# A change to a kernel

A Trainium2 kernel in Tile for eight cores. Each change is traced through the code before it is run; then its result is given, and at the end why.

## The inputs

From the reference program:

~~~python
D_MODEL = 1024
BATCH = 1
SEQ = 1024
DEPTH = 1
CHUNK = 64
N_MEM = 256
MEM_HEADS = 4
MEM_HEAD_DIM = D_MODEL // MEM_HEADS
MIX_WIDTH = D_MODEL
HG_WIDTH = MIX_WIDTH // 2
HG_HEADS = 4
HG_HEAD_DIM = HG_WIDTH // HG_HEADS
SB_WIDTH = MIX_WIDTH - HG_WIDTH
SB_HEADS = 8
SB_HEAD_DIM = SB_WIDTH // SB_HEADS
SB_BLOCK = 128
D_FF = 2816
IN_COLS = 4 * HG_WIDTH + 3 * SB_WIDTH
EPS = 1e-6
kernel_name = "hybrid_hgrn2_stickbreaking_macaron_layer"
_drawn_inputs = setup_float32
def setup_float32(seed: int = 0) -> dict:
    key = jax.random.key(0)
    ks = jax.random.split(key, 24)
    f32 = jnp.float32
    def w(k, shape, fan_in, gain=1.0):
        return (jax.random.normal(k, shape, f32) * (gain * fan_in ** -0.5)).astype(f32)
    def norm_gain(k, shape):
        return (1.0 + 0.02 * jax.random.normal(k, shape, f32)).astype(f32)
    return {
        "x": jax.random.normal(ks[0], (BATCH, SEQ, D_MODEL), f32),
        "mem": jax.random.normal(ks[1], (BATCH, N_MEM, D_MODEL), f32),
        "ffn1_norm": norm_gain(ks[2], (DEPTH, D_MODEL)),
        "ffn1_w_gu": w(ks[3], (DEPTH, D_MODEL, 2 * D_FF), D_MODEL),
        "ffn1_w_down": w(ks[4], (DEPTH, D_FF, D_MODEL), D_FF),
        "mix_norm": norm_gain(ks[5], (DEPTH, D_MODEL)),
        "w_in": w(ks[6], (DEPTH, D_MODEL, IN_COLS), D_MODEL),
        "hg_lb_raw": (0.5 * jax.random.normal(ks[7], (DEPTH + 1, HG_WIDTH), f32)).astype(f32),
        "hg_gnorm": norm_gain(ks[8], (DEPTH, HG_WIDTH)),
        "sb_gnorm": norm_gain(ks[9], (DEPTH, SB_WIDTH)),
        "w_out": w(ks[10], (DEPTH, MIX_WIDTH, D_MODEL), MIX_WIDTH),
        "mem_q_norm": norm_gain(ks[11], (DEPTH, D_MODEL)),
        "mem_kv_norm": norm_gain(ks[12], (DEPTH, D_MODEL)),
        "mem_w_q": w(ks[13], (DEPTH, D_MODEL, D_MODEL), D_MODEL),
        "mem_w_kv": w(ks[14], (DEPTH, D_MODEL, 2 * D_MODEL), D_MODEL),
        "mem_w_o": w(ks[15], (DEPTH, D_MODEL, D_MODEL), D_MODEL),
        "ffn2_norm": norm_gain(ks[16], (DEPTH, D_MODEL)),
        "ffn2_w_gu": w(ks[17], (DEPTH, D_MODEL, 2 * D_FF), D_MODEL),
        "ffn2_w_down": w(ks[18], (DEPTH, D_FF, D_MODEL), D_FF),
        "final_norm": norm_gain(ks[19], (D_MODEL,)),
    }
def setup_float32(seed=0):
    import zlib
    import numpy as np
    out = dict(_drawn_inputs(seed))
    spreads = {}
    factors = {'ffn1_norm': 5.357,
     'mix_norm': 2.816,
     'hg_gnorm': 8.0,
     'sb_gnorm': 14.311,
     'mem_q_norm': 8.0,
     'mem_kv_norm': 8.0,
     'ffn2_norm': 8.0,
     'final_norm': 8.052}
    for name, (base, spread) in spreads.items():
        noise = np.random.default_rng([zlib.crc32(name.encode()), seed]).standard_normal(out[name].shape)
        drawn = base * np.exp(spread * noise) if base else spread * noise
        out[name] = __import__('jax').numpy.asarray(drawn.astype(out[name].dtype))
    for name, factor in factors.items():
        out[name] = (out[name] * factor).astype(out[name].dtype)
    return out
def setup_inputs():
    return {k: jnp.asarray(v).astype(jnp.bfloat16) for k, v in setup_float32(0).items()}
~~~

## The kernel

This version passes the check below. Parts that the changes do not touch are left out, as marked.

~~~python
from concourse import mybir
import concourse.bass as bass
from concourse.masks import make_identity
BF = mybir.dt.bfloat16
F32 = mybir.dt.float32
H = mybir.dt.float16
A = mybir.ActivationFunctionType
ALU = mybir.AluOpType
AX = mybir.AxisListType
ET = mybir.EngineType
ALL = [list(range(8))]
EPS = 1e-6
RC = 63488
R2 = RC + 15872
R3 = R2 + 49152
E0 = 33792
IN_FLIGHT = 4
def input_shard_spec():
    return {"hg_lb_raw": (None, ("core_a", "core_b"))}
def kernel(tc, ins, outs):
    nc = tc.nc
    with (
        tc.sbuf_pool(name="P", bufs=1) as P,
        tc.sbuf_pool(name="R", bufs=1) as R,
        tc.psum_pool(name="PSA", bufs=2) as PSA,
        tc.psum_pool(name="PSM", bufs=4) as PSM,
        tc.psum_pool(name="PST", bufs=2) as PST,
        tc.manual_schedule(engines={ET.Pool, ET.SP, ET.Activation, ET.DVE, ET.PE}),
    ):
        body(tc, nc, ins, outs[0], P, R, PSA, PSM, PST)
def body(tc, nc, ins, out, P, R, PSA, PSM, PST):
    V, S, G, T = nc.vector, nc.scalar, nc.gpsimd, nc.tensor
    pid = nc.sync.partition_id()
    flight = []
    def rt(shape, dt, off, name):
        return R.tile(shape, dt, name=name, offset=off)
    def mm():
        return PSM.tile([128, 512], F32, name="mm")
    def acc():
        return PSA.tile([128, 512], F32, name="acc")
    def trp(dt=H):
        return PST.tile([128, 8, 128], dt, name="tr")
    def after(a, b):
        tc.add_manual_dep(a.ins, b.ins.name,
                          mybir.DependencyInfo(mybir.DependencyClass.Sync, mybir.DependencyReason.DATA),
                          reason="bounded queue")
    def load(o, i):
        ins_ = nc.sync.dma_start(out=o, in_=i)
        if len(flight) >= IN_FLIGHT + 4:
            after(ins_, flight[-IN_FLIGHT])
        flight.append(ins_)
        return ins_
    def copy(eng, o, i):
        if eng is S:
            S.activation(o, i, A.Copy)
        else:
            eng.tensor_copy(o, i)
    def bc(ap, n):
        return ap.unsqueeze(2).to_broadcast([ap.shape[0], ap.shape[1], n])
    def mid_bc(ap, n, m):
        return ap.unsqueeze(1).to_broadcast([ap.shape[0], n, m])
    def bcast(cc, dst, src, sem, kind="rearrange", pattern="R p S f -> S p R f"):
        cc.remote_dma_broadcast_einops(dst[0:src.shape[0]], src[:], remote_sem=sem, **{kind: pattern})
    r1 = rt([128, 8, 256], H, RC, "r1")
    r2 = rt([128, 8, 96], H, RC + 4096, "r2")
    qT = rt([128, 8, 128], H, RC + 5632, "qT")
    kT = rt([128, 8, 128], H, RC + 7680, "kT")
    vr = rt([128, 8, 64], H, RC + 9728, "vr")
    fr = rt([128, 8, 128], H, RC + 10752, "fr")
    qr = rt([128, 8, 128], H, RC + 12800, "qr")
    ir = rt([128, 8, 64], H, RC + 14848, "ir")
    kva = P.tile([128, 8, 512], H, name="kva")
    osr = P.tile([128, 8, 64], H, name="osr")
    ohr = P.tile([128, 8, 64], H, name="ohr")
    for t_ in (qT, kT):
        G.memset(t_[64:128, :, :], 0.0)
    x3 = ins["x"][0].rearrange("(t p) c -> t p c", p=128)
    xs = [rt([128, 1024], BF, 2048 * t, f"x{t}") for t in range(8)]
    wg1 = rt([128, 8, 704], BF, 32768, "wg1")
    wg1h = wg1[:].bitcast(H)
    wgv = ins["ffn1_w_gu"][0].rearrange("(k p) (two c) -> p k two c", p=128, two=2)
    vrow = rt([46, 128], BF, 55808, "vrow")
    load(xs[0][:], x3[0])
    S.dma_start(out=vrow[0:8, :], in_=ins["ffn1_norm"][0].rearrange("(k p) -> k p", p=128))
    S.preload_act_table_set("silu_and_others")
    for i, n in enumerate(("mix_norm", "mem_q_norm", "mem_kv_norm", "ffn2_norm")):
        S.dma_start(out=vrow[8 * i + 8:8 * i + 16, :], in_=ins[n][0].rearrange("(k p) -> k p", p=128))
    S.dma_start(out=vrow[40:44, :], in_=ins["sb_gnorm"][0].rearrange("(k p) -> k p", p=128))
    S.dma_start(out=vrow[44:46, :], in_=ins["hg_lb_raw"][:, :])
    for kh in range(2):
        ks = slice(4 * kh, 4 * kh + 4)
        for two in range(2):
            load(wg1[:, ks, 256 * two:256 * two + 256], wgv[:, ks, two, bass.ds(pid * 256, 256)])
    for t in range(1, 8):
        load(xs[t][:], x3[t])
    for two in range(2):
        load(wg1[:, :, 512 + 96 * two:608 + 96 * two], wgv[:, :, two, bass.ds(pid * 96 + 2048, 96)])
    zer = P.tile([128, 128], BF, name="zer")
    V.memset(zer[:], 0.0)
    warm = P.tile([128, 512], BF, name="hT")
    V.memset(warm[:], 0.0)
    def keep_warm(n, rhs):
        ps = mm()
        for _ in range(n):
            T.matmul(ps[:], zer[:], rhs, start=True, stop=True)
    keep_warm(7, warm[:])
    ident = P.tile([128, 128], BF, name="ident")
    make_identity(nc, ident[:])
    ident_h = P.tile([128, 128], H, name="ident_h")
    V.tensor_copy(ident_h[:], ident[:])
    ident2 = P.tile([128, 128], BF, name="ident2")
    V.tensor_scalar(ident2[:], ident[:], 2.0, None, op0=ALU.mult)
    onesf = P.tile([128, 128], F32, name="onesf")
    V.memset(onesf[:], 1.0)
    epst = P.tile([128, 1], F32, name="epst")
    V.memset(epst[:], EPS)
    mhalf = P.tile([128, 8], F32, name="mhalf")
    V.memset(mhalf[:], -0.5)
    def pow_rstd(dst):
        V.tensor_scalar(dst, dst, 1.0 / 1024, EPS, op0=ALU.mult, op1=ALU.add)
        G.tensor_tensor(dst, dst, mhalf[:, 0:dst.shape[1]], op=ALU.pow)
    vps = trp(BF)
    T.transpose(vps[:, 0, 0:8], vrow[0:8, :], ident[0:8, 0:8])
    vt0 = P.tile([128, 8], F32, name="vt0")
    V.tensor_copy(vt0[:], vps[:, 0, 0:8])
    cc1 = tc.collective(replica_groups=ALL,
                        shared_outs=[t[:] for t in (r1, r2, kva, fr, vr, qr, ir, ohr, osr)] + [qT[0:64], kT[0:64]], sems=9)
    with cc1 as cc:
        s_r1, s_r2, s_kv, s_f, s_sb, s_q, s_iv, s_oh, s_os = cc.sems
        ss1 = P.tile([128, 8], F32, name="ss1")
        sqj = P.tile([128, 1024], BF, name="sqj")
        a1 = rt([128, 8, 256], H, 44032, "a1")
        a2 = rt([128, 8, 96], H, 48128, "a2")
        sil = P.tile([128, 512], H, name="sil")
        xT = []
        def prep(t):
            S.activation(sqj[:], xs[t][:], A.Square, accum_out=ss1[:, t:t + 1])
            xt = rt([128, 8, 128], BF, 16384 + 2048 * t, f"xT{t}")
            ps = trp(BF)
            for k in range(8):
                T.transpose(ps[:, k, :], xs[t][:, k * 128:(k + 1) * 128], ident[:])
            copy(V, xt[:], ps[:])
            xT.append(xt)
            if t:
                pow_rstd(ss1[:, t:t + 1])
        def gate_mm(t, c0, w, between=None):
            ps = mm()
            for k in range(8):
                if k == 4 and between is not None:
                    between()
                T.matmul(ps[:, 0:2 * w], xT[t][:, k, :], wg1h[:, k, c0:c0 + 2 * w], start=(k == 0), stop=(k == 7))
            so = (t % 2) * 256
            S.activation(sil[:, so:so + w], ps[:, 0:w], A.Silu, scale=ss1[:, t:t + 1])
            return ps
        def gate_mul(t, ps, a, w):
            so = (t % 2) * 256
            V.scalar_tensor_tensor(a[:, t, :], ps[:, w:2 * w], ss1[:, t:t + 1], sil[:, so:so + w],
                                   op0=ALU.mult, op1=ALU.mult)
# ... lines 159 to 164 left out
        mT = [P.tile([128, 8, 128], H, name="xr0"), P.tile([128, 8, 128], H, name="mT1")]
# ... lines 166 to 181 left out
        for i, (n, c0) in enumerate((("f", 512), ("sq", 2048), ("sk", 2560), ("q", 0), ("i", 1024), ("sv", 3072), ("g", 1536))):
            w = rt([128, 8, 512], BF, R3 + 8192 * i, f"win_{n}")
            for half in range(4):
                ks = slice(2 * half, 2 * half + 2)
                load(w[:, ks, :], winv[:, ks, c0:c0 + 512])
            wg_in[n] = w
        ssm = P.tile([128, 2], F32, name="ssm")
        def mem_T(t):
            ps = trp()
            for k in range(8):
                T.transpose(ps[:, k, :], memh[:, t, k * 128:(k + 1) * 128], ident_h[:])
            V.tensor_tensor(mT[t][:], ps[:], bc(vt[:, 24:32], 128), op=ALU.mult)
        for t in range(8):
            ps = gate_mm(t, 0, 256, (lambda: prep(1)) if t == 0 else None)
            if t + 2 < 8:
                prep(t + 2)
            gate_mul(t, ps, a1, 256)
            if t == 2:
                trii = P.tile([128, 128], H, name="trii")
                G.memset(trii[:], 1.0)
                G.affine_select(out=trii[:], in_=trii[:], compare_op=ALU.is_ge, fill=0.0, base=0,
                                pattern=[[-1, 128]], channel_multiplier=1)
                mstr = P.tile([128, 128], H, name="mstr")
                G.memset(mstr[:], 1.0)
                G.affine_select(out=mstr[:], in_=mstr[:], compare_op=ALU.is_gt, fill=0.0, base=0,
                                pattern=[[1, 128]], channel_multiplier=-1)
                mincl = P.tile([128, 128], H, name="mincl")
                G.memset(mincl[:], 1.0)
                G.affine_select(out=mincl[:], in_=mincl[:], compare_op=ALU.is_ge, fill=0.0, base=0,
                                pattern=[[1, 128]], channel_multiplier=-1)
                mneg = P.tile([128, 128], BF, name="mneg")
                G.memset(mneg[:], 0.0)
                G.affine_select(out=mneg[:], in_=mneg[:], compare_op=ALU.is_gt, fill=-1e6, base=0,
                                pattern=[[1, 128]], channel_multiplier=-1)
                mpos = P.tile([128, 128], BF, name="mpos")
                G.memset(mpos[:], 0.0)
                G.affine_select(out=mpos[:], in_=mpos[:], compare_op=ALU.is_gt, fill=1e6, base=0,
                                pattern=[[1, 128]], channel_multiplier=-1)
                vps = trp(BF)
                T.transpose(vps[:, 0, 0:46], vrow[:, :], ident[0:46, 0:46])
                vt = P.tile([128, 46], F32, name="vt")
                V.tensor_copy(vt[:], vps[:, 0, 0:46])
            if t == 3:
                for k in range(8):
                    V.tensor_scalar(wg1h[:, k, 512:704], wg1[:, k, 512:704], vt0[:, k:k + 1], None, op0=ALU.mult)
        for m in range(2):
            S.activation(sqj[:], mem[:, m, :], A.Square, accum_out=ssm[:, m:m + 1])
        pow_rstd(ssm[:])
        bcast(cc, r1, a1, s_r1)
# ... lines 231 to 241 left out
        def transposes(dst, src, c0, n, eng):
            ps = trp()
            for c in range(n):
                T.transpose(ps[:, c, :], src[:, c * 128:(c + 1) * 128], ident_h[:])
            copy(eng, dst[:, c0:c0 + n, :], ps[:, 0:n, :])
        y0, y1 = acc(), acc()
        def add_in(y, h, eye, x):
            T.matmul(y[:], eye[:], x[:, h * 512:(h + 1) * 512], start=True, stop=False)
        def down(y, h, lo, hi):
            for c in range(lo, hi):
                T.matmul(y[:], aT[:, c, :], wd1[c // 2][:, c % 2, h * 512:(h + 1) * 512],
                         start=False, stop=(c == 21))
        cc.wait_inc(s_r1, 16, acquire=[r1[:]])
        transposes(aT, r1f[:, 0:1024], 0, 8, V)
        transposes(aT, r1f[:, 1024:2048], 8, 8, S)
        S.preload_act_table_set("natural_log_exp_and_others")
        lbw = P.tile([128, 8], F32, name="lbw")
# ... lines 259 to 265 left out
        down(y0, 0, 0, 16)
        cc.wait_inc(s_r2, 16, acquire=[r2[:]])
        transposes(aT, r2f[:, :], 16, 6, V)
        add_in(y1, 1, ident2, xown)
# ... lines 270 to 272 left out
        ssr = P.tile([128, 16], F32, name="ssr")
        def residual(h, y, scale, xin, xout, col):
            sl = slice(h * 512, (h + 1) * 512)
            V.scalar_tensor_tensor(xout[:, sl], y[:], scale, xin[:, sl], op0=ALU.mult, op1=ALU.add)
            S.activation(sqj[:, sl], xout[:, sl], A.Square, accum_out=ssr[:, col + h:col + h + 1])
        def rstd_of(dst, col, pool):
            V.tensor_tensor(dst, ssr[:, col:col + 1], ssr[:, col + 1:col + 2], op=ALU.add)
            if pool:
                pow_rstd(dst)
            else:
                S.activation(dst, dst, A.Ln, scale=1.0 / 1024, bias=epst[:])
                S.activation(dst, dst, A.Exp, scale=-0.5)
        def new_hT():
            return P.tile([128, 8, 128], H, name="hT")
        def residual_T(ys, scale, xout, col, g0, hT):
            V.tensor_scalar(xout[:, 0:512], ys[0][:], scale, None, op0=ALU.mult)
            S.activation(xout[:, 512:1024], ys[1][:], A.Copy, scale=scale)
            for h in range(2):
                sl = slice(h * 512, (h + 1) * 512)
                ps = trp()
                for c in range(4):
                    T.transpose(ps[:, c, :], xout[:, (4 * h + c) * 128:(4 * h + c + 1) * 128], ident_h[:])
                V.tensor_tensor(hT[:, 4 * h:4 * h + 4, :], ps[:, 0:4, :],
                                bc(vt[:, g0 + 4 * h:g0 + 4 * h + 4], 128), op=ALU.mult)
                S.activation(sqj[:, sl], xout[:, sl], A.Square, accum_out=ssr[:, col + h:col + h + 1])
        def col_proj0(w, c0, hT):
            ps = mm()
            psv = ps[:].rearrange("p (h t) -> p h t", h=4)
            for c in range(4):
                for k in range(4):
                    T.matmul(psv[:, c, :], w[:, k, c0 + c * 128:c0 + (c + 1) * 128], hT[:, k, :],
                             start=(c == 0 and k == 0), stop=False, skip_group_check=True)
            return psv
        def col_proj1(w, c0, hT, psv):
            for c in range(4):
                for k in range(4, 8):
                    T.matmul(psv[:, c, :], w[:, k, c0 + c * 128:c0 + (c + 1) * 128], hT[:, k, :],
                             start=False, stop=(k == 7), skip_group_check=True)
            return psv
        def col_proj(w, c0, hT):
            return col_proj1(w, c0, hT, col_proj0(w, c0, hT))
        x1 = P.tile([128, 1024], H, name="xr1")
# ... lines 315 to 317 left out
        rs2 = P.tile([128, 1], F32, name="rs2")
# ... lines 319 to 321 left out
        rbf = P.tile([128, 128], F32, name="rbf")
        sqs = rt([64, 8, 128], H, 34816, "sqs")
        sks = rt([64, 8, 128], H, 36864, "sks")
# ... lines 325 to 327 left out
        is_ = rt([128, 8, 64], H, 44032, "is")
        def proj_hg(psv, dst):
            for d in range(2):
                V.tensor_tensor(dst[:].rearrange("p (h d) t -> p h d t", d=2)[:, :, d, :], psv,
                                mid_bc(rbf[:], 4, 128), op=ALU.mult)
        def proj_sb(psv, dst):
            d4 = dst[:].rearrange("d (c h) t -> d c h t", h=2)
            for hh in range(2):
                p0 = slice(64 * hh, 64 * hh + 64)
                V.tensor_tensor(d4[:, :, hh, :], psv[p0], mid_bc(rbf[p0], 4, 128), op=ALU.mult)
        def proj_N(n, dst):
            ps = mm()
            for k in range(8):
                T.matmul(ps[:], h2T[:, k, :], wg_in[n][:, k, :], start=(k == 0), stop=(k == 7))
            S.activation(dst, ps[:], A.Copy, scale=rs2[:])
# ... lines 343 to 350 left out
        bcast(cc, kT, sks, s_sb)
        cc.wait_inc(s_f, 16, acquire=[fr[:]])
        e = rt([128, 1024], F32, 18432, "e")
        L1 = rt([128, 1024], F32, 22528, "L1")
        L2 = rt([128, 1024], F32, 26624, "L2")
        B = rt([128, 1024], F32, 30720, "B")
# ... lines 357 to 376 left out
        wmo = rt([128, 8, 1024], BF, R2 + 32768, "wmo")
        for w, n in ((wout, "w_out"), (wmq, "mem_w_q"), (wmo, "mem_w_o")):
            wvw = ins[n][0].rearrange("(k p) c -> p k c", p=128)
            for q in range(8):
                load(w[:, q, :], wvw[:, q, :])
        wg2 = []
        wg2v = ins["ffn2_w_gu"][0].rearrange("(k p) (two b c) -> p k two b c", p=128, two=2, b=8)
        def load_wg2(b):
            w = rt([128, 2, 8, 352], BF, R3 + 11264 * b if b < 5 else 11264 * (b - 5), f"wg2_{b}")
            for two in range(2):
                for kh in range(2):
                    load(w[:, two, 4 * kh:4 * kh + 4, :], wg2v[:, 4 * kh:4 * kh + 4, two, b, :])
            wg2.append(w)
        load_wg2(0)
        for two in range(2):
            load(wkv[:, :, two, :], wkvv[:, :, two, bass.ds(pid * 128, 128)])
        load_wg2(1)
        first = len(flight)
        for b in range(2, 5):
            load_wg2(b)
        cc.wait_inc(s_sb, 32, acquire=[qT[0:64], kT[0:64]])
        qTn = rt([128, 1024], H, 34816, "qTn")
        qTf = qT[:].rearrange("p r t -> p (r t)")
        V.tensor_tensor_scan(B[:], L2[:], L1[:], 0.0, op0=ALU.add, op1=ALU.subtract)
        Bs = B[:].rearrange("p (n t) -> p n t", t=32)
        B4 = B[:].rearrange("p (c i t) -> p c i t", c=8, i=4)
        mids = B4[:, :, :, 15]
        D = rt([128, 1024], F32, 26624, "D")
# ... lines 405 to 407 left out
        Qi = rt([128, 8, 4, 32], BF, 51200, "Qi")
        V.tensor_tensor(D[:].rearrange("p (n t) -> p n t", t=32), Bs, Bs[:, :, 15:16].to_broadcast([128, 32, 32]),
                        op=ALU.subtract)
        G.tensor_scalar(qTn[:], qTf, -0.125, None, op0=ALU.mult)
        ww = P.tile([128, 8, 4, 4], F32, name="ww")
        wwh = P.tile([128, 8, 4, 4], BF, name="wwh")
        fsc = P.tile([128, 7, 4], F32, name="fsc")
        fsh = P.tile([128, 7, 4], BF, name="fsh")
        dcy = P.tile([128, 8], F32, name="dcy")
        G.tensor_tensor(ww[:], mids.unsqueeze(3).to_broadcast([128, 8, 4, 4]),
                        mids.unsqueeze(2).to_broadcast([128, 8, 4, 4]), op=ALU.subtract)
        G.tensor_scalar(ww[:], ww[:], 0.0, None, op0=ALU.min)
        G.tensor_tensor(fsc[:], B4[:, 1:8, :, 15], B4[:, 0:7, 3, 15:16].to_broadcast([128, 7, 4]), op=ALU.subtract)
        V.memset(dcy[:, 0:1], 0.0)
        G.tensor_tensor(Lk[:], Lk[:], D[:], op=ALU.subtract)
        off = [0]
# ... lines 424 to 426 left out
        sp = rt([128, 4608], H, 0, "sp")
        sw = rt([128, 4608], H, 9216, "sw")
        S.preload_act_table_set("softplus")
        pieces = []
        for j in reversed(range(8)):
            c = 0
            n = (8 - j) * 128
            while c < n:
                w = min(512, n - c)
                pieces.append((j, c, w))
                c += w
        for j, c, w in pieces:
            ps = mm()
            o = off[j] + c
            T.matmul(ps[:, 0:w], kT[:, j, :], qTf[:, j * 128 + c:j * 128 + c + w], start=True, stop=(c > 0),
                     skip_group_check=True)
            if c == 0:
                T.matmul(ps[:, 0:128], ident[:], mneg[:], start=False, stop=True, skip_group_check=True)
            S.activation(sp[:, o:o + w], ps[:, 0:w], A.Softplus, scale=0.125)
            lo = max(c, 128)
            if lo < c + w:
                V.tensor_tensor(sp[:, off[j] + lo:o + w], sp[:, off[j] + lo:o + w],
                                sp[:, off[j + 1] + lo - 128:off[j + 1] + c + w - 128], op=ALU.add)
        S.preload_act_table_set("natural_log_exp_and_others")
        S.activation(wwh[:], ww[:], A.Exp)
        S.activation(Kb[:].rearrange("p c i t -> p (c i t)"), Lk[:], A.Exp)
        gx = rt([128, 512], H, 57856, "gx")
        psg = mm()
        for k in range(8):
            T.matmul(psg[:], h2T[:, k, :], wg_in["g"][:, k, :], start=(k == 0), stop=(k == 7))
        def hg_exps():
            S.activation(Eq[:], D[:], A.Exp)
            S.activation(fsh[:], fsc[:], A.Exp)
            S.activation(dcy[:, 1:8], fsc[:, :, 3], A.Exp)
            G.tensor_copy(dcb[:], mid_bc(dcy[:], 64, 8))
            S.activation(gx[:], psg[:], A.Copy, scale=rs2[:])
            V.tensor_scalar(ge[:], gx[:], -1.0, 44.0, op0=ALU.mult, op1=ALU.min)
        Qm4 = Qm[:].rearrange("p (c i t) -> p c i t", c=8, i=4)
        Ki = [Kb, None, None, None]
        for i, ko, eng in ((3, 53248, V), (1, 55296, G), (2, 56320, G)):
            ki = rt([128, 8, i + 1, 32], BF, ko, f"ki{i}")
# ... lines 468 to 473 left out
        At = rt([128, 8, 128], H, 23552, "At")
        oss = rt([128, 8, 64], H, 30720, "oss")
        ohs = rt([128, 8, 64], H, 31744, "ohs")
        op_ = acc()
        opv = op_[:].rearrange("p (c v) -> p c v", c=8)
        def hg_state():
            ps = trp(BF)
            for c in range(8):
                T.transpose(ps[:, c, :], Ki[3][:, c, :, :].rearrange("p i t -> p (i t)"), ident[:])
            cc.wait_inc(s_q, 16, acquire=[qr[:]])
            V.tensor_copy(KdN[:], ps[:])
            V.tensor_tensor(Qm[:], qrf, Eq[:], op=ALU.mult)
            V.tensor_tensor(Qi[:, 1:8, :, :].rearrange("p c i t -> p (c i) t"),
                            Qm4[:, 1:8, :, :].rearrange("p c i t -> p (c i) t"),
                            bc(fsh[:].rearrange("p c i -> p (c i)"), 32), op=ALU.mult)
        def hg_kv():
            cc.wait_inc(s_iv, 32, acquire=[ir[:], vr[:]])
            kvp = mm()
            kvp3 = kvp[:].rearrange("p (v c) -> p v c", c=8)
            for c in range(8):
                T.matmul(kvp3[:, :, c], KdN[:, c, :], ir[:, c, :], start=True, stop=True, skip_group_check=True)
            V.tensor_tensor_scan(Sal[:].rearrange("p v c -> p (v c)"), dcb[:].rearrange("p v c -> p (v c)"),
                                 kvp[:], 0.0, op0=ALU.mult, op1=ALU.add)
        def hg_att(g):
            ps = mm()
            psv = ps[:].rearrange("p (c t) -> p c t", c=4)
            T.matmul(ps[:], zer[:], Qm[:, 0:512], start=True, stop=False, skip_group_check=True)
            for cc_ in range(4):
                c = 4 * g + cc_
                for i in range(4):
                    n = 32 * (i + 1)
                    T.matmul(psv[0:n, cc_, 32 * i:32 * i + 32],
                             Ki[i][:, c, 0:i + 1, :].rearrange("p i t -> p (i t)"), Qm4[:, c, i, :],
                             start=False, stop=(cc_ == 3 and i == 3), skip_group_check=True)
            V.tensor_tensor(At[:, 4 * g:4 * g + 4, :], psv, mid_bc(mincl[:], 4, 128), op=ALU.mult)
        def hg_out():
            for c in range(8):
                T.matmul(opv[:, c, :], At[:, c, :], ir[:, c, :], start=True, stop=(c == 0))
                if c:
                    T.matmul(opv[:, c, :], Qi[:, c, :, :].rearrange("p i t -> p (i t)"), Sal[:, :, c - 1],
                             start=False, stop=True)
            V.tensor_copy(ohs[:].rearrange("p c v -> p (c v)"), op_[:])
            bcast(cc, ohr, ohs, s_oh)
        ops = acc()
        def sb_weights(j, c, w):
            ps = mm()
            o = off[j] + c
            T.matmul(ps[:, 0:w], kT[:, j, :], qTn[:, j * 128 + c:j * 128 + c + w], start=True, stop=False,
                     skip_group_check=True)
            if c == 0:
                T.matmul(ps[:, 0:128], ident[:], mpos[:], start=False, stop=False, skip_group_check=True)
            lo = max(c, 128)
            if lo < c + w:
                T.matmul(ps[:, lo - c:w], mstr[:], sp[:, off[j + 1] + lo - 128:off[j + 1] + c + w - 128],
                         start=False, stop=False, skip_group_check=True)
            T.matmul(ps[:, 0:w], trii[:], sp[:, o:o + w], start=False, stop=True, skip_group_check=True)
            S.activation(sw[:, o:o + w], ps[:, 0:w], A.Exp, scale=-1.0)
        def sb_values(j):
            for i in range(j, 8):
                o = off[j] + (i - j) * 128
                T.matmul(ops[:, i * 64:(i + 1) * 64], sw[:, o:o + 128], vr[:, j, :], start=(j == 7), stop=(j == 0),
                         skip_group_check=True)
        ge = rt([128, 512], F32, 59904, "ge")
        gs = rt([128, 512], H, 61952, "gs")
        def gate(n):
            if n == 0:
                S.activation(ge[:], ge[:], A.Exp)
            elif n == 1:
                S.activation(ge[:], ge[:], A.Ln, bias=1.0)
            else:
                S.activation(gs[:], ge[:], A.Exp, scale=-1.0)
                V.tensor_tensor(gx[:], gx[:], ghg[:], op=ALU.mult)
                V.tensor_tensor(gx[:], gx[:], gs[:], op=ALU.mult)
        hg_steps = {3: hg_state, 5: hg_kv, 6: lambda: hg_att(0), 7: lambda: hg_att(1), 9: hg_out}
        for n, (j, c, w) in enumerate(pieces):
            sb_weights(j, c, w)
            if n == 1:
                hg_exps()
            if n in hg_steps:
                hg_steps[n]()
            if 6 <= n < 9:
                gate(n - 6)
        for j in reversed(range(8)):
            sb_values(j)
        sent = V.tensor_copy(oss[:].rearrange("p c v -> p (c v)"), ops[:])
        after(flight[first], sent)
        bcast(cc, osr, oss, s_os)
        kvs = rt([128, 512], H, 48128, "kvs")
        for n in range(2):
            ps = mm()
            for k in range(8):
                T.matmul(ps[:, 0:128], wkv[:, k, 0, :], mT[n][:, k, :], start=(k == 0), stop=(k == 7))
            S.activation(kvs[:, n * 128:n * 128 + 128], ps[:, 0:128], A.Copy)
            ps = mm()
            for k in range(8):
                T.matmul(ps[:, 0:128], mT[n][:, k, :], wkv[:, k, 1, :], start=(k == 0), stop=(k == 7))
            S.activation(kvs[:, 256 + n * 128:384 + n * 128], ps[:, 0:128], A.Copy)
        bcast(cc, kva, kvs, s_kv, "repeat", "R p f -> S p R f")
        cc.wait_inc(s_oh, 16, acquire=[ohr[:]])
        cc.wait_inc(s_os, 16, acquire=[osr[:]])
        cc.wait_inc(s_kv, 16, acquire=[kva[:]])
    for b in range(5, 8):
        load_wg2(b)
# ... lines 577 to 579 left out
    on = rt([128, 1024], H, E0 + 2048, "on")
    oT = rt([128, 8, 128], H, E0 + 4096, "oT")
    hst = P.tile([128, 12], F32, name="hst")
    def head_rstd(st, hd):
        S.activation(st, st, A.Ln, scale=1.0 / hd, bias=epst[:])
        S.activation(st, st, A.Exp, scale=-0.5)
    def head_scale(dst, f, st, nh):
        V.tensor_tensor(dst.rearrange("p (h d) -> p h d", h=nh), f.rearrange("p (h d) -> p h d", h=nh),
                        bc(st, 512 // nh), op=ALU.mult)
    y0, y1 = acc(), acc()
    def w_out(y, h, lo, hi):
        for c in range(lo, hi):
            T.matmul(y[:], oT[:, c, :], wout[:, c, h * 512:(h + 1) * 512], start=False, stop=(c == 7))
# ... lines 593 to 611 left out
    ps = trp()
# ... lines 613 to 617 left out
    w_out(y0, 0, 4, 8)
    w_out(y1, 1, 4, 8)
    x2 = P.tile([128, 1024], H, name="xr0")
    h3T = new_hT()
    residual_T((y0, y1), 1.0, x2, 2, 16, h3T)
    pq0 = col_proj(wmq, 0, h3T)
    rs3 = P.tile([128, 1], F32, name="rs3")
    rstd_of(rs3[:], 2, False)
    V.tensor_scalar(rs3[:], rs3[:], 0.0625, None, op0=ALU.mult)
    q2T = rt([128, 8, 128], H, E0 + 6144, "q2T")
    pr = rt([128, 4, 256], H, E0 + 8192, "pr")
    mst = P.tile([128, 12], F32, name="mst")
    pT = rt([128, 8, 128], H, E0 + 10240, "pT")
    o2T = rt([128, 8, 128], H, E0 + 12288, "o2T")
    dgh = P.tile([128, 4, 128], H, name="sil")
    sc = [None] * 4
    def scores(g):
        ps = mm()
        psv = ps[:].rearrange("p (h n) -> p h n", h=2)
        for hh in range(2):
            h = 2 * g + hh
            for dc in range(2):
                T.matmul(psv[:, hh, :], q2T[:, 2 * h + dc, :], kva[:, 2 * h + dc, 0:256], start=(dc == 0), stop=(dc == 1))
            sc[h] = psv[:, hh, :]
    def probs(h):
        mx = mst[:, h:h + 1]
        V.tensor_reduce(mx, sc[h], AX.X, ALU.max)
        V.tensor_scalar(mx, mx, rs3[:], -1.0, op0=ALU.mult, op1=ALU.mult)
        S.activation(pr[:, h, :], sc[h], A.Exp, scale=rs3[:], bias=mx, accum_out=mst[:, 4 + h:5 + h])
    def probs_T(h):
        V.reciprocal(mst[:, 8 + h:9 + h], mst[:, 4 + h:5 + h])
        V.tensor_scalar(dgh[:, h, :], ident_h[:], mst[:, 8 + h:9 + h], None, op0=ALU.mult)
        ps = PST.tile([128, 2, 128], F32, name="tr")
        for n in range(2):
            T.matmul(ps[:, n, :], pr[:, h, n * 128:(n + 1) * 128], dgh[:, h, :], start=True, stop=True)
        return ps
    def values(h):
        ps = mm()
        psv = ps[:, 0:256].rearrange("p (r t) -> p r t", r=2)
        for dc in range(2):
            for n in range(2):
                T.matmul(psv[:, dc, :], kva[:, 2 * h + dc, 256 + n * 128:384 + n * 128], pT[:, 2 * h + n, :],
                         start=(n == 0), stop=(n == 1))
        copy(S, o2T[:, 2 * h:2 * h + 2, :], psv)
    def mem_out(h):
        for half, y in ((0, y0), (1, y1)):
            for c in (2 * h, 2 * h + 1):
                T.matmul(y[:], o2T[:, c, :], wmo[:, c, half * 512:(half + 1) * 512], start=False, stop=(c == 7))
    y0, y1 = acc(), acc()
    copy(V, q2T[:, 0:4, :], pq0)
    psv = col_proj0(wmq, 512, h3T)
    scores(0)
    col_proj1(wmq, 512, h3T, psv)
    copy(S, q2T[:, 4:8, :], psv)
    probs(0)
    probs(1)
    scores(1)
    for h, y in ((0, y0), (1, y1)):
        add_in(y, h, ident_h, x2)
    keep_warm(3, wmo[:, 0, 0:512])
    def probs_pT(h):
        ps = probs_T(h)
        if h < 2:
            probs(h + 2)
        copy(V, pT[:, 2 * h:2 * h + 2, :], ps[:])
    probs_pT(0)
    keep_warm(1, wmo[:, 0, 0:512])
    probs_pT(1)
    values(0)
    probs_pT(2)
    values(1)
    mem_out(0)
    probs_pT(3)
    values(2)
    mem_out(1)
    values(3)
    mem_out(2)
    mem_out(3)
    gfin = rt([128, 1024], BF, E0 + 27648, "gfin")
    load(gfin[:], ins["final_norm"][:].partition_broadcast(128))
    for n in range(11):
        w = rt([128, 2, 1024], BF, R2 + 4096 * n, f"wd2_{n}")
        for two in range(2):
            load(w[:, two, :], wdv2[n][:, two, :])
        wd2.append(w)
    x3_ = P.tile([128, 1024], H, name="xr1")
    h4T = new_hT()
    def gu2(p_, two, b, ks):
        for k in ks:
            T.matmul(p_[:, 0:352], h4T[:, k, :], wg2[b][:, two, k, :], start=(k == 0), stop=(k == 7))
# ... lines 708 to 712 left out
    rs4 = P.tile([128, 1], F32, name="rs4")
    rstd_of(rs4[:], 4, True)
    af = rt([128, 2816], H, E0 + 14336, "af")
    sil = P.tile([128, 512], H, name="sil")
    aT2 = rt([128, 22, 128], H, E0 + 19968, "aT2")
    done = 0
    for b in range(8):
# ... lines 720 to 727 left out
        sl = sil[:, 0:352]
        S.activation(sl, pg[:, 0:352], A.Silu, scale=rs4[:])
        V.scalar_tensor_tensor(af[:, b * 352:(b + 1) * 352], pu[:, 0:352], rs4[:], sl,
                               op0=ALU.mult, op1=ALU.mult)
    x4 = rt([128, 1024], F32, E0 + 0, "x4")
    u = rt([128, 1024], H, E0 + 4096, "u")
    yall = rt([128, 8, 1024], H, R3, "yall")
    yn = rt([128, 8, 1024], BF, R3 + 16384, "yn")
    rs5 = P.tile([128, 1], F32, name="rs5")
    rs5a = P.tile([128, 8, 1], F32, name="rs5a")
    pieces = ((0, 512), (512, 768), (768, 896), (896, 1024))
    with tc.collective(replica_groups=ALL, shared_outs=[yall[:], rs5a[:]], sems=2) as cc:
        s_y, s_rs = cc.sems
        for n, (lo, hi) in enumerate(pieces):
            y = acc()
            for c in range(22):
                T.matmul(y[:, 0:hi - lo], aT2[:, c, :], wd2[c // 2][:, c % 2, lo:hi], start=(c == 0), stop=(c == 21))
                if n == 0 and c == 18:
                    transposes(aT2, af[:, 19 * 128:22 * 128], 19, 3, V)
            V.scalar_tensor_tensor(x4[:, lo:hi], y[:, 0:hi - lo], 0.5, x3_[:, lo:hi], op0=ALU.mult, op1=ALU.add)
            S.activation(sqj[:, lo:hi], x4[:, lo:hi], A.Square, accum_out=ssr[:, 6 + n:7 + n])
            V.tensor_tensor(u[:, lo:hi], x4[:, lo:hi], gfin[:, lo:hi], op=ALU.mult)
            if 0 < n < 3:
                V.tensor_tensor(ssr[:, 6:7], ssr[:, 6:7], ssr[:, 6 + n:7 + n], op=ALU.add)
            cc.remote_dma_broadcast_einops(yall[:, :, lo:hi], u[:, lo:hi], remote_sem=s_y,
                                           repeat="R p f -> S p R f")
        V.tensor_tensor(rs5[:], ssr[:, 6:7], ssr[:, 9:10], op=ALU.add)
        pow_rstd(rs5[:])
        bcast(cc, rs5a, rs5, s_rs, "repeat", "R p f -> S p R f")
        cc.wait_inc(s_y, 64, acquire=[yall[:]])
        cc.wait_inc(s_rs, 16, acquire=[rs5a[:]])
    ov = out[0].rearrange("(r p) c -> p r c", p=128)
    for r in range(8):
        V.tensor_scalar(yn[:, r, :], yall[:, r, :], rs5a[:, r, :], None, op0=ALU.mult)
        nc.sync.dma_start(out=ov[:, r, :], in_=yn[:, r, :])
~~~

## The check

Each version is built for the chip and then run in the instruction-level simulator with its race detector on. The run must end, and the outputs must be finite and agree with the reference within bounds. A version can fail by a data race, a semaphore race, a deadlock, NaN or inf, wrong values, a read of memory that it has not written, or a refusal by the build. The simulator fills memory that was never written with NaN and refuses most reads of bytes that still belong to an earlier tile. Tile gives a tile its slot at its first write; tiles of one tag take their slots in the order in which the code first writes them, while other ready work may be reordered; a deadlock over slots is found when the kernel is built.

## Change 1, to the kernel above

~~~diff
--- before.py
+++ after.py
@@ -72,21 +72,15 @@
     kva = P.tile([128, 8, 512], H, name="kva")
     osr = P.tile([128, 8, 64], H, name="osr")
     ohr = P.tile([128, 8, 64], H, name="ohr")
-    for t_ in (qT, kT):
-        G.memset(t_[64:128, :, :], 0.0)
     x3 = ins["x"][0].rearrange("(t p) c -> t p c", p=128)
     xs = [rt([128, 1024], BF, 2048 * t, f"x{t}") for t in range(8)]
     wg1 = rt([128, 8, 704], BF, 32768, "wg1")
     wg1h = wg1[:].bitcast(H)
     wgv = ins["ffn1_w_gu"][0].rearrange("(k p) (two c) -> p k two c", p=128, two=2)
     vrow = rt([46, 128], BF, 55808, "vrow")
-    load(xs[0][:], x3[0])
+    S.dma_start(out=xs[0][:], in_=x3[0])
     S.dma_start(out=vrow[0:8, :], in_=ins["ffn1_norm"][0].rearrange("(k p) -> k p", p=128))
     S.preload_act_table_set("silu_and_others")
-    for i, n in enumerate(("mix_norm", "mem_q_norm", "mem_kv_norm", "ffn2_norm")):
-        S.dma_start(out=vrow[8 * i + 8:8 * i + 16, :], in_=ins[n][0].rearrange("(k p) -> k p", p=128))
-    S.dma_start(out=vrow[40:44, :], in_=ins["sb_gnorm"][0].rearrange("(k p) -> k p", p=128))
-    S.dma_start(out=vrow[44:46, :], in_=ins["hg_lb_raw"][:, :])
     for kh in range(2):
         ks = slice(4 * kh, 4 * kh + 4)
         for two in range(2):
@@ -103,7 +97,7 @@
         ps = mm()
         for _ in range(n):
             T.matmul(ps[:], zer[:], rhs, start=True, stop=True)
-    keep_warm(7, warm[:])
+    keep_warm(5, warm[:])
     ident = P.tile([128, 128], BF, name="ident")
     make_identity(nc, ident[:])
     ident_h = P.tile([128, 128], H, name="ident_h")
@@ -119,6 +113,12 @@
     def pow_rstd(dst):
         V.tensor_scalar(dst, dst, 1.0 / 1024, EPS, op0=ALU.mult, op1=ALU.add)
         G.tensor_tensor(dst, dst, mhalf[:, 0:dst.shape[1]], op=ALU.pow)
+    for t_ in (qT, kT):
+        G.memset(t_[64:128, :, :], 0.0)
+    for i, n in enumerate(("mix_norm", "mem_q_norm", "mem_kv_norm", "ffn2_norm")):
+        G.dma_start(out=vrow[8 * i + 8:8 * i + 16, :], in_=ins[n][0].rearrange("(k p) -> k p", p=128))
+    G.dma_start(out=vrow[40:44, :], in_=ins["sb_gnorm"][0].rearrange("(k p) -> k p", p=128))
+    G.dma_start(out=vrow[44:46, :], in_=ins["hg_lb_raw"][:, :])
     vps = trp(BF)
     T.transpose(vps[:, 0, 0:8], vrow[0:8, :], ident[0:8, 0:8])
     vt0 = P.tile([128, 8], F32, name="vt0")
@@ -192,17 +192,19 @@
                 T.transpose(ps[:, k, :], memh[:, t, k * 128:(k + 1) * 128], ident_h[:])
             V.tensor_tensor(mT[t][:], ps[:], bc(vt[:, 24:32], 128), op=ALU.mult)
         for t in range(8):
-            ps = gate_mm(t, 0, 256, (lambda: prep(1)) if t == 0 else None)
+            ps = gate_mm(t, 0, 256)
+            if t == 0:
+                prep(1)
             if t + 2 < 8:
                 prep(t + 2)
             gate_mul(t, ps, a1, 256)
             if t == 2:
                 trii = P.tile([128, 128], H, name="trii")
-                G.memset(trii[:], 1.0)
+                G.memset(trii[:], -8.0)
                 G.affine_select(out=trii[:], in_=trii[:], compare_op=ALU.is_ge, fill=0.0, base=0,
                                 pattern=[[-1, 128]], channel_multiplier=1)
                 mstr = P.tile([128, 128], H, name="mstr")
-                G.memset(mstr[:], 1.0)
+                G.memset(mstr[:], -8.0)
                 G.affine_select(out=mstr[:], in_=mstr[:], compare_op=ALU.is_gt, fill=0.0, base=0,
                                 pattern=[[1, 128]], channel_multiplier=-1)
                 mincl = P.tile([128, 128], H, name="mincl")
@@ -212,10 +214,6 @@
                 mneg = P.tile([128, 128], BF, name="mneg")
                 G.memset(mneg[:], 0.0)
                 G.affine_select(out=mneg[:], in_=mneg[:], compare_op=ALU.is_gt, fill=-1e6, base=0,
-                                pattern=[[1, 128]], channel_multiplier=-1)
-                mpos = P.tile([128, 128], BF, name="mpos")
-                G.memset(mpos[:], 0.0)
-                G.affine_select(out=mpos[:], in_=mpos[:], compare_op=ALU.is_gt, fill=1e6, base=0,
                                 pattern=[[1, 128]], channel_multiplier=-1)
                 vps = trp(BF)
                 T.transpose(vps[:, 0, 0:46], vrow[:, :], ident[0:46, 0:46])
@@ -387,15 +385,11 @@
                 for kh in range(2):
                     load(w[:, two, 4 * kh:4 * kh + 4, :], wg2v[:, 4 * kh:4 * kh + 4, two, b, :])
             wg2.append(w)
-        load_wg2(0)
         for two in range(2):
             load(wkv[:, :, two, :], wkvv[:, :, two, bass.ds(pid * 128, 128)])
-        load_wg2(1)
-        first = len(flight)
-        for b in range(2, 5):
+        first = len(flight) + 2
+        for b in range(5):
             load_wg2(b)
-        cc.wait_inc(s_sb, 32, acquire=[qT[0:64], kT[0:64]])
-        qTn = rt([128, 1024], H, 34816, "qTn")
         qTf = qT[:].rearrange("p r t -> p (r t)")
         V.tensor_tensor_scan(B[:], L2[:], L1[:], 0.0, op0=ALU.add, op1=ALU.subtract)
         Bs = B[:].rearrange("p (n t) -> p n t", t=32)
@@ -408,7 +402,6 @@
         Qi = rt([128, 8, 4, 32], BF, 51200, "Qi")
         V.tensor_tensor(D[:].rearrange("p (n t) -> p n t", t=32), Bs, Bs[:, :, 15:16].to_broadcast([128, 32, 32]),
                         op=ALU.subtract)
-        G.tensor_scalar(qTn[:], qTf, -0.125, None, op0=ALU.mult)
         ww = P.tile([128, 8, 4, 4], F32, name="ww")
         wwh = P.tile([128, 8, 4, 4], BF, name="wwh")
         fsc = P.tile([128, 7, 4], F32, name="fsc")
@@ -435,13 +428,18 @@
                 w = min(512, n - c)
                 pieces.append((j, c, w))
                 c += w
-        for j, c, w in pieces:
-            ps = mm()
-            o = off[j] + c
+        def logits(ps, j, c, w):
             T.matmul(ps[:, 0:w], kT[:, j, :], qTf[:, j * 128 + c:j * 128 + c + w], start=True, stop=(c > 0),
                      skip_group_check=True)
             if c == 0:
                 T.matmul(ps[:, 0:128], ident[:], mneg[:], start=False, stop=True, skip_group_check=True)
+        held = {}
+        for n, (j, c, w) in enumerate(pieces):
+            ps = acc() if n in (6, 7) else mm()
+            o = off[j] + c
+            logits(ps, j, c, w)
+            if n >= 6:
+                held[(j, c)] = ps
             S.activation(sp[:, o:o + w], ps[:, 0:w], A.Softplus, scale=0.125)
             lo = max(c, 128)
             if lo < c + w:
@@ -451,7 +449,7 @@
         S.activation(wwh[:], ww[:], A.Exp)
         S.activation(Kb[:].rearrange("p c i t -> p (c i t)"), Lk[:], A.Exp)
         gx = rt([128, 512], H, 57856, "gx")
-        psg = mm()
+        psg = PST.tile([128, 512], F32, name="tr")
         for k in range(8):
             T.matmul(psg[:], h2T[:, k, :], wg_in["g"][:, k, :], start=(k == 0), stop=(k == 7))
         def hg_exps():
@@ -474,8 +472,6 @@
         At = rt([128, 8, 128], H, 23552, "At")
         oss = rt([128, 8, 64], H, 30720, "oss")
         ohs = rt([128, 8, 64], H, 31744, "ohs")
-        op_ = acc()
-        opv = op_[:].rearrange("p (c v) -> p c v", c=8)
         def hg_state():
             ps = trp(BF)
             for c in range(8):
@@ -507,6 +503,8 @@
                              start=False, stop=(cc_ == 3 and i == 3), skip_group_check=True)
             V.tensor_tensor(At[:, 4 * g:4 * g + 4, :], psv, mid_bc(mincl[:], 4, 128), op=ALU.mult)
         def hg_out():
+            op_ = acc()
+            opv = op_[:].rearrange("p (c v) -> p c v", c=8)
             for c in range(8):
                 T.matmul(opv[:, c, :], At[:, c, :], ir[:, c, :], start=True, stop=(c == 0))
                 if c:
@@ -514,20 +512,18 @@
                              start=False, stop=True)
             V.tensor_copy(ohs[:].rearrange("p c v -> p (c v)"), op_[:])
             bcast(cc, ohr, ohs, s_oh)
-        ops = acc()
         def sb_weights(j, c, w):
-            ps = mm()
+            ps = held.get((j, c))
             o = off[j] + c
-            T.matmul(ps[:, 0:w], kT[:, j, :], qTn[:, j * 128 + c:j * 128 + c + w], start=True, stop=False,
-                     skip_group_check=True)
-            if c == 0:
-                T.matmul(ps[:, 0:128], ident[:], mpos[:], start=False, stop=False, skip_group_check=True)
+            if ps is None:
+                ps = mm()
+                logits(ps, j, c, w)
             lo = max(c, 128)
             if lo < c + w:
                 T.matmul(ps[:, lo - c:w], mstr[:], sp[:, off[j + 1] + lo - 128:off[j + 1] + c + w - 128],
                          start=False, stop=False, skip_group_check=True)
             T.matmul(ps[:, 0:w], trii[:], sp[:, o:o + w], start=False, stop=True, skip_group_check=True)
-            S.activation(sw[:, o:o + w], ps[:, 0:w], A.Exp, scale=-1.0)
+            S.activation(sw[:, o:o + w], ps[:, 0:w], A.Exp, scale=0.125)
         def sb_values(j):
             for i in range(j, 8):
                 o = off[j] + (i - j) * 128
@@ -545,7 +541,7 @@
                 V.tensor_tensor(gx[:], gx[:], ghg[:], op=ALU.mult)
                 V.tensor_tensor(gx[:], gx[:], gs[:], op=ALU.mult)
         hg_steps = {3: hg_state, 5: hg_kv, 6: lambda: hg_att(0), 7: lambda: hg_att(1), 9: hg_out}
-        for n, (j, c, w) in enumerate(pieces):
+        for n, (j, c, w) in enumerate(pieces[6:] + pieces[:6]):
             sb_weights(j, c, w)
             if n == 1:
                 hg_exps()
@@ -553,6 +549,7 @@
                 hg_steps[n]()
             if 6 <= n < 9:
                 gate(n - 6)
+        ops = acc()
         for j in reversed(range(8)):
             sb_values(j)
         sent = V.tensor_copy(oss[:].rearrange("p c v -> p (c v)"), ops[:])
@@ -626,27 +623,25 @@
     V.tensor_scalar(rs3[:], rs3[:], 0.0625, None, op0=ALU.mult)
     q2T = rt([128, 8, 128], H, E0 + 6144, "q2T")
     pr = rt([128, 4, 256], H, E0 + 8192, "pr")
-    mst = P.tile([128, 12], F32, name="mst")
     pT = rt([128, 8, 128], H, E0 + 10240, "pT")
     o2T = rt([128, 8, 128], H, E0 + 12288, "o2T")
     dgh = P.tile([128, 4, 128], H, name="sil")
-    sc = [None] * 4
-    def scores(g):
+    sc = []
+    mst = [P.tile([128, 4], F32, name=f"mst{h}") for h in range(4)]
+    def scores(h):
         ps = mm()
-        psv = ps[:].rearrange("p (h n) -> p h n", h=2)
-        for hh in range(2):
-            h = 2 * g + hh
-            for dc in range(2):
-                T.matmul(psv[:, hh, :], q2T[:, 2 * h + dc, :], kva[:, 2 * h + dc, 0:256], start=(dc == 0), stop=(dc == 1))
-            sc[h] = psv[:, hh, :]
+        for dc in range(2):
+            T.matmul(ps[:, 0:256], q2T[:, 2 * h + dc, :], kva[:, 2 * h + dc, 0:256], start=(dc == 0), stop=(dc == 1))
+        sc.append(ps[:, 0:256])
     def probs(h):
-        mx = mst[:, h:h + 1]
-        V.tensor_reduce(mx, sc[h], AX.X, ALU.max)
-        V.tensor_scalar(mx, mx, rs3[:], -1.0, op0=ALU.mult, op1=ALU.mult)
-        S.activation(pr[:, h, :], sc[h], A.Exp, scale=rs3[:], bias=mx, accum_out=mst[:, 4 + h:5 + h])
+        m = mst[h]
+        V.tensor_reduce(m[:, 0:1], sc[h], AX.X, ALU.max)
+        V.tensor_scalar(m[:, 1:2], m[:, 0:1], rs3[:], -1.0, op0=ALU.mult, op1=ALU.mult)
+        S.activation(pr[:, h, :], sc[h], A.Exp, scale=rs3[:], bias=m[:, 1:2], accum_out=m[:, 2:3])
     def probs_T(h):
-        V.reciprocal(mst[:, 8 + h:9 + h], mst[:, 4 + h:5 + h])
-        V.tensor_scalar(dgh[:, h, :], ident_h[:], mst[:, 8 + h:9 + h], None, op0=ALU.mult)
+        m = mst[h]
+        V.reciprocal(m[:, 3:4], m[:, 2:3])
+        V.tensor_scalar(dgh[:, h, :], ident_h[:], m[:, 3:4], None, op0=ALU.mult)
         ps = PST.tile([128, 2, 128], F32, name="tr")
         for n in range(2):
             T.matmul(ps[:, n, :], pr[:, h, n * 128:(n + 1) * 128], dgh[:, h, :], start=True, stop=True)
@@ -659,40 +654,43 @@
                 T.matmul(psv[:, dc, :], kva[:, 2 * h + dc, 256 + n * 128:384 + n * 128], pT[:, 2 * h + n, :],
                          start=(n == 0), stop=(n == 1))
         copy(S, o2T[:, 2 * h:2 * h + 2, :], psv)
-    def mem_out(h):
-        for half, y in ((0, y0), (1, y1)):
-            for c in (2 * h, 2 * h + 1):
-                T.matmul(y[:], o2T[:, c, :], wmo[:, c, half * 512:(half + 1) * 512], start=False, stop=(c == 7))
+    def mem_out(h, half):
+        for c in (2 * h, 2 * h + 1):
+            T.matmul((y0, y1)[half][:], o2T[:, c, :], wmo[:, c, half * 512:(half + 1) * 512],
+                     start=False, stop=(c == 7))
     y0, y1 = acc(), acc()
     copy(V, q2T[:, 0:4, :], pq0)
     psv = col_proj0(wmq, 512, h3T)
     scores(0)
+    probs(0)
+    scores(1)
     col_proj1(wmq, 512, h3T, psv)
     copy(S, q2T[:, 4:8, :], psv)
-    probs(0)
     probs(1)
-    scores(1)
     for h, y in ((0, y0), (1, y1)):
         add_in(y, h, ident_h, x2)
-    keep_warm(3, wmo[:, 0, 0:512])
+    scores(2)
+    scores(3)
     def probs_pT(h):
         ps = probs_T(h)
         if h < 2:
             probs(h + 2)
         copy(V, pT[:, 2 * h:2 * h + 2, :], ps[:])
     probs_pT(0)
-    keep_warm(1, wmo[:, 0, 0:512])
     probs_pT(1)
     values(0)
     probs_pT(2)
     values(1)
-    mem_out(0)
+    for half in range(2):
+        mem_out(0, half)
     probs_pT(3)
     values(2)
-    mem_out(1)
+    for half in range(2):
+        mem_out(1, half)
     values(3)
-    mem_out(2)
-    mem_out(3)
+    for half in range(2):
+        mem_out(2, half)
+        mem_out(3, half)
     gfin = rt([128, 1024], BF, E0 + 27648, "gfin")
     load(gfin[:], ins["final_norm"][:].partition_broadcast(128))
     for n in range(11):
@@ -735,26 +733,26 @@
     yn = rt([128, 8, 1024], BF, R3 + 16384, "yn")
     rs5 = P.tile([128, 1], F32, name="rs5")
     rs5a = P.tile([128, 8, 1], F32, name="rs5a")
-    pieces = ((0, 512), (512, 768), (768, 896), (896, 1024))
+    pieces = ((0, 256), (256, 512), (512, 768), (768, 896), (896, 1024))
     with tc.collective(replica_groups=ALL, shared_outs=[yall[:], rs5a[:]], sems=2) as cc:
         s_y, s_rs = cc.sems
         for n, (lo, hi) in enumerate(pieces):
             y = acc()
             for c in range(22):
                 T.matmul(y[:, 0:hi - lo], aT2[:, c, :], wd2[c // 2][:, c % 2, lo:hi], start=(c == 0), stop=(c == 21))
-                if n == 0 and c == 18:
+                if n == 0 and c == 12:
                     transposes(aT2, af[:, 19 * 128:22 * 128], 19, 3, V)
             V.scalar_tensor_tensor(x4[:, lo:hi], y[:, 0:hi - lo], 0.5, x3_[:, lo:hi], op0=ALU.mult, op1=ALU.add)
             S.activation(sqj[:, lo:hi], x4[:, lo:hi], A.Square, accum_out=ssr[:, 6 + n:7 + n])
             V.tensor_tensor(u[:, lo:hi], x4[:, lo:hi], gfin[:, lo:hi], op=ALU.mult)
-            if 0 < n < 3:
+            if 0 < n < 4:
                 V.tensor_tensor(ssr[:, 6:7], ssr[:, 6:7], ssr[:, 6 + n:7 + n], op=ALU.add)
             cc.remote_dma_broadcast_einops(yall[:, :, lo:hi], u[:, lo:hi], remote_sem=s_y,
                                            repeat="R p f -> S p R f")
-        V.tensor_tensor(rs5[:], ssr[:, 6:7], ssr[:, 9:10], op=ALU.add)
+        V.tensor_tensor(rs5[:], ssr[:, 6:7], ssr[:, 10:11], op=ALU.add)
         pow_rstd(rs5[:])
         bcast(cc, rs5a, rs5, s_rs, "repeat", "R p f -> S p R f")
-        cc.wait_inc(s_y, 64, acquire=[yall[:]])
+        cc.wait_inc(s_y, 80, acquire=[yall[:]])
         cc.wait_inc(s_rs, 16, acquire=[rs5a[:]])
     ov = out[0].rearrange("(r p) c -> p r c", p=128)
     for r in range(8):
~~~

### Trace

1. Inventory, in diff order.
- Prologue: the `qT`/`kT` memsets move below `pow_rstd`. `xs[0]` loads on the Activation queue, `vrow[8:46]` on the Pool queue. `keep_warm` runs 5.
- Gate loop: `prep(1)` runs after `gate_mm(0)`. `trii` and `mstr` are filled with -8; `mpos` goes.
- Loads: `wkv` before all `wg2`; `first = len(flight) + 2`. Removed: `cc.wait_inc(s_sb, 32, acquire=[qT[0:64], kT[0:64]])` and `qTn`.
- Logits: pieces 6 to 11 stay in PSUM (`held`), two under tag acc, four under mm. `psg` goes to tag tr, `op_` and `ops` are made later, the exponent scale is 0.125.
- Memory attention: four `mst{h}` tiles, one bank per head's scores, warm-up matmuls removed.
- Tail: five pieces, `ssr` columns 6 to 10, `s_y` 80.

2. Prologue. The first transpose reads `vrow[0:8, :]`, still loaded by `S.dma_start`; rows 8 to 45 are read at t == 2 and are written by `G.dma_start` earlier in the code, same tile, so Tile's tracking orders them. No cast or transpose is in these DMAs. The memsets touch partitions 64 to 127; remote data goes to 0 to 63, so there is no overlap. `xs[0]` leaving `flight` only shifts the bounded-queue edges by one.

3. Gate loop. Does `gate_mm(1)` find `xT[1]`? At t=0 `prep(1)` appends it, then `prep(2)`; at t=5 `prep(7)` is last. The index order is 0, 1, 2, ..., 7, with the `prep(0)` call among lines left out. Closed by `xT.append(xt)`.

4. Loads. After the two `wkv` loads, `first` is the third load of `wg2_0`. `after(flight[first], sent)` holds it until the copy out of `ops`. Could `sent` need something behind it? `sent` needs `sw`, `vr`, `kT`, `qT` and `wg_in["g"]`; `wkv` is read only after `sent` and is queued ahead. `wg2_0` to `wg2_4` occupy R3 to R3+56320, over `win_*`; those readers precede. No cycle shows.

5. The removed wait. Who writes `qT[0:64]` and `kT[0:64]`? The printed `bcast(cc, kT, sks, s_sb)` sends to every core's `kT`; the constant 32 and the acquire list imply the matching `qT` send, whose line is left out. The only local writes printed are the memsets of 64 to 127. `s_sb` appears in the printed code at the unpacking, the `kT` send and the removed wait. Is a replacement added? Each added line of the diff was checked: the only added `wait_inc` is `s_y, 80`. The other waits are `s_r1`, `s_r2`, `s_f`, `s_q`, `s_iv` (32, for `ir` and `vr`), `s_oh`, `s_os` and `s_kv`. None covers `qT` or `kT`.

6. Could an unseen line still hold one? The omitted parts are unchanged, and the passing version had its wait of 32 for the two 16-count arrivals at the removed line. A second is not assumed.

7. Does another wait order these arrivals? Before the first `logits`, PE has consumed data depending on `s_f`. That counts arrivals of `fr`, a different broadcast. The Trainium skill's DMA page states that two DMAs through one engine are not ordered and that only the full completion count says the data landed. So `s_f` gives nothing about `kT`. Also, `s_q` and `s_iv` are waited for later, inside `hg_state` and `hg_kv`.

8. First reader: `T.matmul(ps[:, 0:w], kT[:, j, :], qTf[:, ...])` with n=0, j=7, w=128. It reads all 128 partitions of `kT[:, 7, :]` and `qT[:, 7, :]`, of which 0 to 63 come from core 7's remote write. No semaphore links that write to PE on this core. It is an unordered write and read of the same SBUF bytes. Depending on timing, the bytes could also be unwritten.

9. Remaining logits. Lengths 128, 256, 384, 512, 512+128, 512+256, 512+384, 512+512 make 12 pieces. n=6,7 take both acc slots, n=8 to 11 all four mm slots. `psg` takes a tr slot of 2048 bytes, one bank, read by `hg_exps` at n=1, before `hg_state` allocates a tr at n=3. In the second loop trips 0 to 5 use `held`; mm is next needed by `hg_kv` at n=5, after trip 2 released piece 8 through its Exp. `hg_out` at n=9 takes an acc slot freed by trip 0 or 1; `ops` follows. No slot cycle.

10. Sign and scale: exp(0.125·(qk − 8·cumsum)) equals the old exp(−(−0.125·qk + cumsum)). Masked entries hold −1e6 now, and held +1e6 with the old scale of −1.0, giving 0 either way. The later matmuls use `start=False` into bits set by `logits`, so they add.

11. Memory attention. Scores 3 needs a free mm slot; `probs(0)` and `copy(S, q2T[:, 4:8, :], psv)`, both issued before, release those of scores 0 and `psv`. `scores(1)` reads `q2T` chunks 2 and 3, from the first copy. `values(0)` finds a free slot: `psv`, scores 0 and scores 1 are all released before it, and only scores 2 and 3 can still hold one. Columns 0 to 3 of `mst{h}` are each written before read.

12. Tail. Five sends of 16 make 80. Columns 7, 8, 9 fold into 6 under `0 < n < 4`, and column 10 is added last; `ssr` has 16. The transposes at c == 12 precede use of chunk 19.

13. Weighing. Every other hunk closes. The lost `s_sb` wait leaves remote writes into `qT` and `kT` unordered with PE's reads on every schedule. The race detector is expected to report this; a never-written read or a builder's objection to an unacquired shared output are lesser possibilities. The forecast is a data race.

Verdict before the run: it fails with a data race (chance of passing: 4 in 100).

### Result

The version failed with a data race.

~~~text
concourse.bass_interp.WorkerRaceCondition: Worker process crashed during simulation: 1 (exit code 1), 2 (exit code 1), 3 (exit code 1), 4 (exit code 1), 5 (exit code 1), 6 (exit code 1), 7 (exit code 1), 8 (exit code 1)
Worker 8 raised bass_rust.RaceCondition: Multi-core race on kT_116: prior op issued by core 7, current op issued by core 7 (detected on core 7)
READ(kT_116) without proper synchronization with prior op WRITE(kT_116) that updates collective_4_88 to 4, but this READ only waited on collective_4_88 >= 0.
Prior Instruction I-850 :  PL RemoteDMABroadcastHostgenTriggerAnt wait:S[DVE_88]>=79 out=[dt.float16@kT_116_set:[[1024, 64], [1, 1024]]] in=[dt.float16@sks_768_set:[[1024, 64], [1, 1024]]] contiguous_bytes=256 remote_sem=105 remote_sem_name=collective_4_88 local_sem_update=SyncUpdate(sync_type='semaphore', id=131, ant_name='DMAHOSTGEN1_88', update_mode='sem-add-imm', update_value=16, update_reg=None) src_stride_d=256 src_stride_i=262144 src_stride_j=0 dst_stride_s=256 dst_stride_i=262144 dst_stride_j=0 dim_i=64 dim_j=1 dst_shared=False cce=0 cce_dtype=0 replica_group_size=8 port_peer_only=Fals [cut]
Current Instruction I-2731 :  PE Ldweights wait:S[DMAHOSTGEN1_88]>=32 in=[dt.float16@kT_116_set+896:[[1024, 128], [1, 128]]] tile_size=(128, 128) tile_position=(0, 0)  layer=timed_kernel
Prior Instruction Traceback:
File "kernel.py", line 30, in kernel
body(tc, nc, ins, outs[0], P, R, PSA, PSM, PST)
File "kernel.py", line 349, in body
bcast(cc, kT, sks, s_sb)
File "kernel.py", line 63, in bcast
cc.remote_dma_broadcast_einops(dst[0:src.shape[0]], src[:], remote_sem=sem, **{kind: pattern})
~~~

## Trying a fix

Steps 5 and 8 found it: `collective_4` is `s_sb`, prior I-850 the `kT` send (its line is cut), and current I-2731 reads `kT_116` at +896, j=7, at count 0. The announcement of 32, acquiring both buffers, must return before `qTf` and the logits; no other printed wait is missing.

~~~diff
--- before.py
+++ after.py
@@ -391,4 +391,5 @@
         for b in range(5):
             load_wg2(b)
+        cc.wait_inc(s_sb, 32, acquire=[qT[0:64], kT[0:64]])
         qTf = qT[:].rearrange("p r t -> p (r t)")
         V.tensor_tensor_scan(B[:], L2[:], L1[:], 0.0, op0=ALU.add, op1=ALU.subtract)
~~~

Two pushes of 16 make 32, so every later logits read of `qT` and `kT` waits for the full count, as in the passing version. The line adds no tile and executes nothing by itself. The remaining risk is a fault hidden behind the early stop: the held PSUM slots, the load gated by `sent`, or the tail count of 80. Recounting the printed lines leaves these consistent, so a pass is likely. Chance of passing: 90 in 100.

The patched version passed the check.

The run confirms that restoring the wait ends the reported race and that the rest of the change passes beside it; no hunk was tested alone, and the patched version was not run on a chip. The patch cures the fault and gives up only the removal of this line. "Must return before `qTf`" asks too much: `qTf` is a view, and the first reads are in `logits`. The `qT` send in "Two pushes" rests on a left-out line.

## Why change 1 failed

The rule that decides the case is a settled fact of the tools: by default a `wait_inc` executes nothing and orders this core's later accesses to the buffers in its `acquire` list. Before the change, the removed line gave that order to `qT[0:64]` and `kT[0:64]`.

A chip could be harmed as well: without the line PE is free to read before the peers' data lands.

The trace in hindsight. The forecast was right. Steps 5 and 8 decided it, and what they find about the lost wait holds.

Step 4 is false in "those readers precede": the `psg` matmuls reading `wg_in["g"]` come after `load_wg2` in the code, and `win_g` (R3+49152 to R3+57344) overlaps `wg2_4` (R3+45056 to R3+56320). The order comes from Tile, which makes the first write of `wg2_4` wait for the last use of `win_g`. True at most through queue order, and not as data flow, is "`sent` needs ... `wg_in["g"]`": `ops` is fed by `sw` and `vr`. The patched version has both arrangements and passed.

Step 5's "The other waits are" omits `s_rs`.

Step 7's "PE has consumed data depending on `s_f`" has no printed support; lines are left out. Step 3 rests on an unseen `prep(0)`. The failing run settles step 6: no second wait covers this read.

To carry over. When a change deletes a block around a collective, check each removed `wait_inc`: its `acquire` list names the buffers whose later reads and writes it ordered against the peers' pushes. Look for another wait that orders them; a wait for a different broadcast's count, or for the sender's local counter, does not by itself replace it.
